# A change to a kernel

A Trainium2 kernel in Tile. Each change is traced through the code before it is run; then its result is given, and at the end why.

## The inputs

From the reference program:

~~~python
D_MODEL = 1024
BATCH = 1
SEQ = 512
DEPTH = 2
DEC_BATCH = 8
DEC_SEQ = 16
PAST_LEN = 128
CHUNK = 64
N_META = 16
D_MIX = D_MODEL
DQK = 64
DVA = 2 * DQK
W_A = D_MIX // 2
H_A = W_A // DVA
C_CONV = D_MIX // 4
CONV_W = 31
DK_C = 64
DV_C = 64
H_C = (D_MIX // 4) // DV_C
D_FF = 2816
FFN_CONV_W = 3
N_BUCKETS = 32
MAX_DIST = 128
Q_BLOCK = 128
REC_BLOCK = 16
EPS = 1e-6
NEG = -1e30
IN_SIZES = (H_A * 2 * DQK, H_A * 2 * DQK, W_A, 2 * C_CONV, H_C * DK_C, H_C * DV_C, H_C * DK_C, H_C * DV_C)
IN_COLS = sum(IN_SIZES)
kernel_name = "hymba_diffattn_conformer_hgrn2_stream"
_drawn_inputs = setup_inputs
def setup_inputs(seed: int = 0) -> dict:
    key = jax.random.key(seed)
    ks = jax.random.split(key, 40)
    def nrm(k, shape, s):
        return jax.random.normal(k, shape, jnp.float32) * s
    return {
        'x_prompt': nrm(ks[0], (BATCH, SEQ, D_MODEL), 1.0),
        'x_sample': nrm(ks[1], (DEC_BATCH, DEC_SEQ, D_MODEL), 1.0),
        'cache_k': nrm(ks[2], (DEPTH, DEC_BATCH, PAST_LEN, H_A, 2, DQK), 1.0),
        'cache_v': nrm(ks[3], (DEPTH, DEC_BATCH, PAST_LEN, H_A, DVA), 1.0),
        'state_conv': nrm(ks[4], (DEPTH, DEC_BATCH, CONV_W - 1, C_CONV), 0.5),
        'state_hgrn': nrm(ks[5], (DEPTH, DEC_BATCH, H_C, DK_C, DV_C), 0.3),
        'state_ffn': nrm(ks[6], (DEPTH, DEC_BATCH, FFN_CONV_W - 1, D_FF), 0.7),
        'meta_tokens': nrm(ks[7], (N_META, D_MODEL), 1.0),
        'rel_bias': nrm(ks[8], (N_BUCKETS, H_A), 0.5),
        'g_mix': 1.0 + nrm(ks[9], (DEPTH, D_MODEL), 0.02),
        'w_in': nrm(ks[10], (DEPTH, D_MODEL, IN_COLS), D_MODEL ** -0.5),
        'g_q': 1.0 + nrm(ks[11], (DEPTH, DQK), 0.02),
        'g_k': 1.0 + nrm(ks[12], (DEPTH, DQK), 0.02),
        'lam_q1': nrm(ks[13], (DEPTH, DQK), 0.1),
        'lam_k1': nrm(ks[14], (DEPTH, DQK), 0.1),
        'lam_q2': nrm(ks[15], (DEPTH, DQK), 0.1),
        'lam_k2': nrm(ks[16], (DEPTH, DQK), 0.1),
        'g_diff': 1.0 + nrm(ks[17], (DEPTH, W_A), 0.02),
        'conv_w': nrm(ks[18], (DEPTH, CONV_W, C_CONV), CONV_W ** -0.5),
        'conv_b': nrm(ks[19], (DEPTH, C_CONV), 0.02),
        'ln_g': 1.0 + nrm(ks[20], (DEPTH, C_CONV), 0.02),
        'ln_b': nrm(ks[21], (DEPTH, C_CONV), 0.02),
        'lb_logits': nrm(ks[22], (DEPTH, H_C * DK_C), 0.5),
        'g_hgrn': 1.0 + nrm(ks[23], (DEPTH, H_C * DV_C), 0.02),
        'w_out': nrm(ks[24], (DEPTH, D_MIX, D_MODEL), D_MIX ** -0.5),
        'g_ffn': 1.0 + nrm(ks[25], (DEPTH, D_MODEL), 0.02),
        'w_up': nrm(ks[26], (DEPTH, D_MODEL, 2 * D_FF), D_MODEL ** -0.5),
        'ffn_conv_w': nrm(ks[27], (DEPTH, FFN_CONV_W, D_FF), FFN_CONV_W ** -0.5),
        'ffn_conv_b': nrm(ks[28], (DEPTH, D_FF), 0.02),
        'w_down': nrm(ks[29], (DEPTH, D_FF, D_MODEL), D_FF ** -0.5),
        'g_final': 1.0 + nrm(ks[30], (D_MODEL,), 0.02),
    }
def setup_inputs(seed=0):
    import zlib
    import numpy as np
    out = dict(_drawn_inputs(seed))
    spreads = {}
    factors = {'g_q': 3.919,
     'g_k': 2.912,
     'g_diff': 4.077,
     'conv_b': 3.295,
     'ln_g': 6.049,
     'ln_b': 6.304,
     'g_hgrn': 7.573,
     'ffn_conv_b': 4.15,
     'g_final': 2.77}
    for name, (base, spread) in spreads.items():
        noise = np.random.default_rng([zlib.crc32(name.encode()), seed]).standard_normal(out[name].shape)
        drawn = base * np.exp(spread * noise) if base else spread * noise
        out[name] = __import__('jax').numpy.asarray(drawn.astype(out[name].dtype))
    for name, factor in factors.items():
        out[name] = (out[name] * factor).astype(out[name].dtype)
    return out
~~~

## The kernel

This version passes the check below. Parts that the changes do not touch are left out, as marked.

~~~python
import math
from contextlib import ExitStack
import numpy as np
import concourse.bass as bass
import concourse.tile as tile
from concourse import mybir
from concourse._compat import with_exitstack
F32 = mybir.dt.float32
F32R = mybir.dt.float32r
I32 = mybir.dt.int32
AF = mybir.ActivationFunctionType
ALU = mybir.AluOpType
AX = mybir.AxisListType
D = 1024
NM = 16
TP = 528
NS = 8
SL = 16
T = 656
HC = 328
PAST = 128
DFF = 2816
NFF = 22
CW = 31
EPS = 1e-6
NEG = -1e30
LS = 656
NSLOT = 57
NDMA = 12
TPS = 2
NU = 3
FE = 2
NR = 4
QES = (0, 0)
NPG = 2
PARTS = (((0, 4), (4, 6), (10, 6), (16, 6)), ((0, 6), (6, 6), (12, 6), (18, 4)))
DOWN = (((11, 4.7), (53, 5), (95, 4.7)), ((25, 5.2), (67, 5.2), (109, 3)))
SPLIT = ((3, 8, 24, 38, 49, 66, 83, 91, 108, 122, 133), (3, 8, 21, 50, 58, 63, 88, 98, 105, 126, 133))
FR = 15
BK = 24
ORDER = "k0 q0 v0 z0 i0 c0 b0 b1 a0 a1 z1 k1 v1 q1 i1 c1 k2 q2 v2 g1 g0 k3 q3 v3"
NW = 4
CA, CB, CC = ((0, 328), (328, 656)), ((12, 334), (334, 656)), ((16, 336), (336, 656))
NE = 7
WA = 2
CF = ((16, 400), (400, 656))
YP = ((1, 4), (1, 4))
LEVELS = (1, 2, 4, 8, 16, 32, 64)
KORD = [4, 5, 6, 7, 0, 1, 2, 3]
COLS, NCOL = {}, 0
# ... lines 51 to 55 left out
NGAIN = 52
def constants():
# ... lines 58 to 62 left out
    for h in LEVELS[1:]:
        s, j = idx[:, None], np.arange(64)[None, :]
        mk.append((s // (2 * h) == j // h) & (s % (2 * h) < h))
    cst["mk"] = np.concatenate(mk, axis=1)
    cst["sm"] = idx[:, None] // 16 == np.arange(8)[None, :]
# ... lines 68 to 81 left out
def pack(x):
    x = {k: np.asarray(v) for k, v in x.items()}
    cst, onehot = constants()
    def ch(a):
        return a.reshape(-1, 128).T
    small = dict(cst)
    for nm, src in (("g_mix", "g_mix"), ("g_ffn", "g_ffn"), ("g_fin", "g_final"), ("g_hgrn", "g_hgrn"), ("ln_g", "ln_g"),
                    ("g_diff", "g_diff"), ("ln_b", "ln_b"), ("conv_b", "conv_b"), ("lb", "lb_logits"),
                    ("ffn_b", "ffn_conv_b"), ("cvw", "conv_w"), ("fcw", "ffn_conv_w")):
        small[nm] = ch(x[src])
    small["g_q"] = np.concatenate([x["g_q"].T, x["g_q"].T])
    small["g_k"] = np.concatenate([x["g_k"].T, x["g_k"].T])
# ... lines 94 to 102 left out
    def blk(w, order=None):
        l, k, n = w.shape
        w = w.reshape(l, k // 128, 128, n // 128, 128)
        if order is not None:
            w = w[:, order]
        return w.transpose(0, 3, 2, 1, 4).reshape(l, n // 128, 128, k)
# ... lines 109 to 113 left out
OUTS = [("y", (8, 128, T - NM)), ("k", (2, 4, 128, T)), ("v", (2, 4, 128, T)), ("conv", (2, 2, 128, 270)),
        ("hgrn_p", (2, 2, 128, 64)), ("hgrn_s", (2, 2, 128, NS * 64)), ("ffn", (2, 128, NFF * 18))]
def unpack(r):
    y = r["y"].reshape(D, T - NM).T
    k = r["k"].transpose(0, 3, 1, 2).reshape(2, T, 4, 2, 64)
    v = r["v"].transpose(0, 3, 1, 2)
    conv = r["conv"].reshape(2, 256, 9, 30).transpose(0, 2, 3, 1)
    hp = r["hgrn_p"].reshape(2, 1, 4, 64, 64)
    hs = r["hgrn_s"].reshape(2, 4, 64, NS, 64).transpose(0, 3, 1, 2, 4)
    ffn = r["ffn"].reshape(2, 128, NFF, 9, 2).transpose(0, 3, 4, 2, 1).reshape(2, 9, 2, DFF)
    out = (y[:TP - NM].reshape(1, 512, D), y[TP - NM:].reshape(NS, SL, D),
           k[:, :TP].reshape(2, 1, TP, 4, 2, 64), v[:, :TP].reshape(2, 1, TP, 4, 128), conv[:, :1], hp, ffn[:, :1],
           k[:, TP:].reshape(2, NS, SL, 4, 2, 64), v[:, TP:].reshape(2, NS, SL, 4, 128), conv[:, 1:], hs, ffn[:, 1:])
    return tuple(np.ascontiguousarray(a) for a in out)
def dims(ap, *d, off=0):
    return bass.AP(ap.tensor, ap.offset + off, [list(ap.ap[0])] + [list(x) for x in d])
@with_exitstack
def trunk_kernel(ctx: ExitStack, tc: tile.TileContext, i: dict, o: dict, depth: int = 2):
    nc = tc.nc
    ctx.enter_context(nc.allow_non_contiguous_dma(reason="head and state slices"))
    const = ctx.enter_context(tc.tile_pool(name="const", bufs=1))
    wraw = ctx.enter_context(tc.tile_pool(name="wraw", bufs=NR))
    wsp = ctx.enter_context(tc.tile_pool(name="wsp", bufs=NW))
    wcb = ctx.enter_context(tc.tile_pool(name="wcb", bufs=NU))
    slots = ctx.enter_context(tc.tile_pool(name="slots", bufs=NSLOT))
    evs = ctx.enter_context(tc.tile_pool(name="evs", bufs=NE))
    small = ctx.enter_context(tc.tile_pool(name="small", bufs=8))
    psd = ctx.enter_context(tc.tile_pool(name="psd", bufs=3, space=bass.MemoryType.PSUM))
    psb = ctx.enter_context(tc.tile_pool(name="psb", bufs=5, space=bass.MemoryType.PSUM))
    V, A, G, PE = nc.vector, nc.scalar, nc.gpsimd, nc.tensor
    def S(name, dt=F32):
        return slots.tile([128, T], dt, tag="S", name=name)
    def SE(name):
        return evs.tile([128, 674], F32, tag="E", name=name)
    def PB(name):
        return psb.tile([128, 512], F32, tag="b", name=name)
    def PD(name):
        return psd.tile([128, 512], F32, tag="d", name=name)
    turn_ = {"n": 0}
    def PX(name):
        turn_["n"] += 1
        return (PD, PB, PB, PD, PB, PB, PD, PB)[turn_["n"] % 8](name)
    QE = [(A.copy, V.tensor_copy, G.tensor_copy)[n] for n in QES]
    HV = [slice(0, HC), slice(HC, T)]
    cst = const.tile([128, NCOL], F32, name="cst")
    xs = [S(f"x{m}") for m in range(8)]
    xdr = tc.dram_tile([8, 128, T], F32, name="x_scr")
    def sm_(name):
        c, w = COLS[name]
        return cst[:, c:c + w]
    ident, b64 = sm_("id"), sm_("b64")
    def mask(n):
        c = COLS["mk"][0] + (n - 1) * 64
        return cst[:, c:c + 64]
    onesd = const.tile([128, 3, 128], F32, name="onesd")
    for n, val in enumerate((1.0 / D, 1.0 / 128, 1.0 / 256)):
        G.memset(onesd[:, n], val)
    epsb = const.tile([128, 1], F32, name="epsb")
    G.memset(epsb, EPS)
    warm = const.tile([128, 1], F32, name="warm")
    A.activation(out=warm, in_=epsb, func=AF.Square)
# ... lines 175 to 177 left out
    V.tensor_scalar(out=gs, in0=gs, scalar1=-0.5, scalar2=None, op0=ALU.mult)
    def par(name, k):
        c = COLS[name][0] + k
        return cst[:, c:c + 1]
    cvw = sm_("cvw")
    fcw = sm_("fcw").rearrange("p (l n) -> p l n", l=2)
    neglam = const.tile([128, 2], F32, name="neglam")
    cvec = const.tile([128, 2], F32, name="cvec")
    lb = const.tile([128, 2, 2], F32, name="lb")
    omlb = const.tile([128, 2, 2], F32, name="omlb")
    gdl = const.tile([128, 8], F32, name="gdl")
    BS8 = const.tile([96, 4, 144], F32, name="BS8")
    scr = tc.dram_tile([4, 128, LS], F32, name="bias_scr")
    def setup():
# ... lines 192 to 199 left out
        lsum = const.tile([128, 2, 2], F32, name="lsum")
        V.tensor_reduce(out=lsum, in_=lprod, op=ALU.add, axis=AX.X)
        lexp = const.tile([128, 2, 2], F32, name="lexp")
        A.activation(out=lexp, in_=lsum, func=AF.Exp)
        V.tensor_tensor(out=neglam, in0=lexp[:, 1], in1=lexp[:, 0], op=ALU.subtract)
# ... lines 205 to 210 left out
        lbe = const.tile([128, 2, 2], F32, name="lbe")
        lbt = const.tile([128, 2], F32, name="lbt")
        lbl = sm_("lb").rearrange("p (l t) -> p l t", l=2)
        V.tensor_tensor(out=lbt, in0=lbl[:, 0], in1=lbl[:, 1], op=ALU.max)
        for l in range(2):
            V.tensor_tensor(out=lbe[:, l], in0=lbl[:, l], in1=lbt, op=ALU.subtract)
        A.activation(out=lbe, in_=lbe, func=AF.Exp)
        V.tensor_tensor(out=lbt, in0=lbe[:, 0], in1=lbe[:, 1], op=ALU.add)
        V.reciprocal(out=lbt, in_=lbt)
        V.memset(lb[:, 0], 0.0)
        V.tensor_tensor(out=lb[:, 1], in0=lbe[:, 1], in1=lbt, op=ALU.mult)
        V.tensor_scalar(out=omlb, in0=lb, scalar1=-1.0, scalar2=1.0, op0=ALU.mult, op1=ALU.add)
# ... lines 223 to 225 left out
        relb = const.tile([32, 4], F32, name="relb")
# ... lines 227 to 230 left out
        V.tensor_scalar(out=rb[:32, :512].rearrange("p (h n) -> p h n", h=4), in0=dims(relb, (1, 4), (0, 128)), scalar1=8.0,
                        scalar2=None, op0=ALU.mult)
        for h in range(4):
            fs = S(f"fs{h}")
            for c in range(2):
                ps = PB(f"bps{h}{c}")
                PE.matmul(ps[:, :HC], lhsT=rb[:32, h * 128:(h + 1) * 128], rhs=oh[:32, HV[c]], start=True, stop=True)
                A.copy(fs[:, HV[c]], ps[:, :HC])
            nc.sync.dma_start(out=scr[h], in_=fs[:, :LS])
        for s3 in range(3):
# ... lines 241 to 244 left out
    qx = [const.tile([128, 9, 2, 16], F32, name=f"qx{n}") for n in range(2)]
    for t in qx:
        G.memset(t, 0.0)
    GPW = 2 + TP + NS * 18
    def norm_r(ones, srcs, nm, cc=CA):
        r = S(f"r_{nm}")
        t = S(f"rt_{nm}")
        for c, (a, b) in enumerate(cc):
            ps = PB(f"np_{nm}{c}")
            n = b - a
            for j, s in enumerate(srcs):
                PE.matmul(ps[:, :n], lhsT=ones, rhs=s[:, a:b], start=j == 0, stop=j == len(srcs) - 1)
            A.activation(out=r[:, a:b], in_=ps[:, :n], func=AF.Abs_reciprocal_sqrt, bias=epsb, scale=1.0)
            A.activation(out=t[:, a:b], in_=r[:, a:b], func=AF.Square)
            V.scalar_tensor_tensor(out=t[:, a:b], in0=ps[:, :n], scalar=EPS, in1=t[:, a:b], op0=ALU.add, op1=ALU.mult)
        a, b = cc[0][0], cc[-1][1]
        V.scalar_tensor_tensor(out=r[:, a:b], in0=t[:, a:b], scalar=-3.0, in1=r[:, a:b], op0=ALU.add, op1=ALU.mult)
        return r
    start = {"on": False}
    def seq(ins):
        if start["on"]:
            tc.keep_in_program_order(ins)
            start[ins.ins.engine] = ins.ins
    def split(src, g, nm, a=0):
        hi = S(f"hi_{nm}", F32R)
        lo = S(f"lo_{nm}", F32R)
        if g is None:
            A.copy(hi[:, a:T], src[:, a:T])
            V.tensor_tensor(out=lo[:, a:T], in0=src[:, a:T], in1=hi[:, a:T].bitcast(F32), op=ALU.subtract)
        else:
            seq(A.activation(out=hi[:, a:T], in_=src[:, a:T], func=AF.Identity, scale=g))
            seq(V.scalar_tensor_tensor(out=lo[:, a:T], in0=src[:, a:T], scalar=g, in1=hi[:, a:T].bitcast(F32), op0=ALU.mult,
                                       op1=ALU.subtract))
        return hi, lo
    def w_load(w, k0, kt, parts=None):
        raw = wraw.tile([128, 8, 128], F32, tag="raw", name="raw")
        for a, b in parts or ((0, kt),):
            nc.sync.dma_start(out=raw[:, a:b], in_=w[:, (k0 + a) * 128:(k0 + b) * 128].rearrange("p (k n) -> p k n", n=128))
        return raw
    def unit_s(name):
        return S(name, F32R)[:, :512].rearrange("p (k n) -> p k n", n=128)
    def w_split(raw, kt, a=0, own=False):
        half = 4 if kt in (4, 8) else 3
        units = []
        while a < kt:
# ... lines 290 to 292 left out
            else:
                hi = wsp.tile([128, 4, 128], F32R, tag="whi", name="whi")
                lo = wsp.tile([128, 4, 128], F32R, tag="wlo", name="wlo")
            seq(A.copy(hi[:, :n], raw[:, a:a + n]))
            seq(V.tensor_tensor(out=lo[:, :n], in0=raw[:, a:a + n], in1=hi[:, :n].bitcast(F32), op=ALU.subtract))
            units += [(hi, lo, m) for m in range(n)]
            a += n
        return units
    def weights(w, k0, kt, own=False):
        return w_split(w_load(w, k0, kt), kt, 0, own)
    def mm3(ps, unit, rr, ab, first, last):
        whi, wlo, n = unit
        hi, lo = rr
        a, b = ab
        for j, (ww, r) in enumerate(((whi, hi), (whi, lo), (wlo, hi))):
            PE.matmul(ps[:, :b - a], lhsT=ww[:, n], rhs=r[:, a:b], start=first and j == 0, stop=last and j == 2)
    def gemm1(units, ks, rhs, nm, ab, P=PD):
        ps = P(f"d_{nm}")
        for k in range(len(ks)):
            mm3(ps, units[k], rhs[ks[k]], ab, k == 0, k == len(ks) - 1)
        return ps
    def gemm(units, ks, rhs, nm, cc=CA, P=PD):
        return [gemm1(units, ks, rhs, f"{c}_{nm}", cc[c], P) for c in range(2)]
    def gemm_group(unit_lists, ks, rhs, nm, cc=CA):
        ps = [[PD(f"e0_{nm}"), PD(f"e1_{nm}")], [PD(f"e2_{nm}"), PB(f"e3_{nm}")], [PB(f"e4_{nm}"), PB(f"e5_{nm}")]]
        last = len(ks) - 1
        for k in range(len(ks)):
            for m, units in enumerate(unit_lists):
                for c in range(2):
                    mm3(ps[m][c], units[k], rhs[ks[k]], cc[c], k == 0, k == last)
        return ps
    def evict_r(ps, r, nm):
        t = SE(nm)
        for c, (a, b) in enumerate(CA):
            V.tensor_tensor(out=t[:, a:b], in0=ps[c][:, :b - a], in1=r[:, a:b], op=ALU.mult)
        return t
    sq_acc = {}
    def sq_add(m, ab=(0, T), E=None):
        a, b = ab
        sq = S(f"sq{m}")
        seq(A.activation(out=sq[:, a:b], in_=xs[m][:, a:b], func=AF.Square))
        if m == 0:
            sq_acc["t"] = sq
        else:
            t = sq_acc["t"]
            seq((E or (V if m == 7 else G)).tensor_tensor(out=t[:, a:b], in0=t[:, a:b], in1=sq[:, a:b], op=ALU.add))
    def add_x(m, ps, cc=CA):
        for c, (a, b) in enumerate(cc):
            V.tensor_tensor(out=xs[m][:, a:b], in0=ps[c][:, :b - a], in1=xs[m][:, a:b], op=ALU.add)
    def x_out(m):
        nc.sync.dma_start(out=xdr[m], in_=xs[m][:, :T])
    def x_in(m, xsrc):
        xs[m] = S(f"x{m}")
        nc.sync.dma_start(out=xs[m][:, :T], in_=xsrc[m])
    def tok_major(src, nm):
        ps = PB(f"tm_{nm}")
        for j in range(4):
            PE.transpose(ps[:, j * 128:(j + 1) * 128], src[:, j * 128:(j + 1) * 128], ident)
        ps2 = PB(f"tm2_{nm}")
        PE.transpose(ps2[:, :128], src[:, 528:656], ident)
        PE.transpose(ps2[:16, 128:256], src[:, 512:528], ident)
        t = S(f"tok_{nm}")
        A.copy(t[:, :512], ps)
        A.copy(t[:, 512:640], ps2[:, :128])
        t2 = small.tile([16, 128], F32, tag="tok2", name="tok2", bufs=2)
        A.copy(t2, ps2[:16, 128:256])
        return t, t2
    def attention(l, h, got, mix):
        def norm_qk(e, nm, gn, sq):
            rr = norm_r(b64, [sq], f"{nm}n{l}{h}")
            V.scalar_tensor_tensor(out=e[:, :T], in0=e[:, :T], scalar=par(gn, l), in1=rr[:, :T], op0=ALU.mult, op1=ALU.mult)
        def square(e, nm):
            sq = S(f"{nm}sq{l}{h}")
            A.activation(out=sq[:, :T], in_=e[:, :T], func=AF.Square)
            return sq
        while ("k", h) not in got:
            yield
        k = got["k", h]
        E8 = S(f"E8{l}{h}")
        nc.sync.dma_start(out=E8[:, :TP], in_=bass.AP(scr.tensor, scr.offset + h * 128 * LS + 127, [[LS - 1, 128], [1, TP]]))
        G.memset(E8[0:64, 464:528], NEG)
        sq = square(k, "k")
        yield
        norm_qk(k, "k", "g_k", sq)
        while ("q", h) not in got:
            yield
        q = got["q", h]
        sq = square(q, "q")
        yield
        norm_qk(q, "q", "g_q", sq)
        nc.sync.dma_start(out=o["k"][l, h], in_=k[:, :T])
        while ("v", h) not in got:
            yield
        vt, vt2 = tok_major(got["v", h], f"v{l}{h}")
        nc.sync.dma_start(out=o["v"][l, h], in_=got["v", h][:, :T])
        oh_ = S(f"oh{l}{h}")
        P, AT = {}, {}
        def scores(t):
            nk = 144 + 128 * t
            q0 = 16 + 128 * t
            mx = small.tile([128, 4], F32, tag="mx", name="mx")
            sm = small.tile([128, 2], F32, tag="sm", name="sm")
            p = [S(f"p{c}_{l}{h}{t}") for c in range(2)]
            nn = 1 if t < 3 else 2
            w = nk // nn
            ps = PB(f"sc{l}{h}{t}") if t == 0 else None
            for c in range(2):
                for n in range(nn):
                    if t > 0:
                        ps, o0 = PB(f"sc{l}{h}{t}{c}{n}"), 0
                    else:
                        o0 = c * 256
                    PE.matmul(ps[:, o0:o0 + w], lhsT=q[64 * c:64 * c + 64, q0:q0 + 128],
                              rhs=k[64 * c:64 * c + 64, n * w:(n + 1) * w], start=True, stop=True)
                    V.tensor_tensor_reduce(out=p[c][:, n * w:(n + 1) * w], in0=ps[:, o0:o0 + w],
                                           in1=E8[:, TP - nk + n * w:TP - nk + (n + 1) * w], op0=ALU.add, op1=ALU.max,
                                           accum_out=mx[:, n * 2 + c:n * 2 + c + 1], scale=0.125, scalar=-3.0e38)
            if nn == 2:
                V.tensor_tensor(out=mx[:, 0:2], in0=mx[:, 0:2], in1=mx[:, 2:4], op=ALU.max)
            V.tensor_scalar(out=mx[:, 0:2], in0=mx[:, 0:2], scalar1=-1.0, scalar2=None, op0=ALU.mult)
            for c in range(2):
                A.activation(out=p[c][:, :nk], in_=p[c][:, :nk], func=AF.Exp, bias=mx[:, c:c + 1], scale=1.0,
                             accum_out=sm[:, c:c + 1])
            V.reciprocal(out=sm, in_=sm)
            V.tensor_tensor(out=sm[:, 1:2], in0=sm[:, 1:2], in1=neglam[:, l:l + 1], op=ALU.mult)
            G.tensor_scalar(out=p[0][:, :nk], in0=p[0][:, :nk], scalar1=sm[:, 0:1], scalar2=0.0, op0=ALU.mult, op1=ALU.add)
            V.scalar_tensor_tensor(out=p[0][:, :nk], in0=p[1][:, :nk], scalar=sm[:, 1:2], in1=p[0][:, :nk], op0=ALU.mult,
                                   op1=ALU.add)
            P[t] = p[0]
        def turn(t):
            nk = 144 + 128 * t
            p = P.pop(t)
            aT = S(f"aT{l}{h}{t}")
            ps = PB(f"aTp{l}{h}{t}")
            for j in range(t + 1):
                PE.transpose(ps[:, j * 128:(j + 1) * 128], p[:, j * 128:(j + 1) * 128], ident)
            ps2 = PB(f"aTq{l}{h}{t}")
            PE.transpose(ps2[:16, :128], p[:, nk - 16:nk], ident)
            A.copy(aT[:, :(t + 1) * 128], ps[:, :(t + 1) * 128])
            A.copy(aT[:16, 512:640], ps2[:16, :128])
            AT[t] = aT
        def pv(t):
            q0 = 16 + 128 * t
            aT = AT.pop(t)
            po = PB(f"po{l}{h}{t}")
            for j in range(t + 1):
                PE.matmul(po[:, :128], lhsT=vt[:, j * 128:(j + 1) * 128], rhs=aT[:, j * 128:(j + 1) * 128], start=j == 0,
                          stop=False)
            if t < 3:
                PE.matmul(po[:, :128], lhsT=vt[:16, (t + 1) * 128:(t + 2) * 128], rhs=aT[:16, 512:640], start=False, stop=True)
            else:
                PE.matmul(po[:, :128], lhsT=vt2, rhs=aT[:16, 512:640], start=False, stop=True)
            A.copy(oh_[:, q0:q0 + 128], po[:, :128])
        x = qx[h % 2]
        kp, vp = [], []
        def past(nm, lst):
            for g in range(2):
                t = S(f"{nm}{l}{h}{g}")
                nc.sync.dma_start(out=t[:, :512], in_=i[nm][l, h, :, g * 512:(g + 1) * 512])
                lst.append(t)
        sv = {}
        def s_scores():
            ps = PB(f"ss{l}{h}")
            for s in range(9):
                g, s3 = s // 3, s % 3
                kk = min(s, 7)
                own = k[:, 528 + 16 * s:544 + 16 * s] if s < 8 else k[:, 0:16]
                out = ps[32 * s3:32 * s3 + 32, g * 144:g * 144 + 144]
                lq = x[:, s].rearrange("p c t -> p (c t)")
                PE.matmul(out[:, :128], lhsT=lq, rhs=kp[kk // 4][:, (kk % 4) * 128:(kk % 4) * 128 + 128], start=True, stop=True)
                PE.matmul(out[:, 128:], lhsT=lq, rhs=own, start=True, stop=True)
            pw = S(f"pw{l}{h}")
            pwv = pw[:96, :432].rearrange("p (g n) -> p g n", g=3)
            psv = ps[:96, :432].rearrange("p (g n) -> p g n", g=3)
            V.tensor_tensor(out=pwv, in0=psv, in1=dims(BS8[:, h], (0, 3), (1, 144)), op=ALU.add)
            V.memset(pwv[64:96, 2, :128], NEG)
            mx = small.tile([128, 3], F32, tag="mx3", name="mx3")
            sm = small.tile([128, 3], F32, tag="sm3", name="sm3")
            V.tensor_reduce(out=mx[:96], in_=pwv, op=ALU.max, axis=AX.X)
            V.tensor_scalar(out=mx[:96], in0=mx[:96], scalar1=-0.125, scalar2=None, op0=ALU.mult)
            for g in range(3):
                A.activation(out=pwv[:, g], in_=pwv[:, g], func=AF.Exp, bias=mx[:96, g:g + 1], scale=0.125,
                             accum_out=sm[:96, g:g + 1])
            V.reciprocal(out=sm[:96], in_=sm[:96])
            V.tensor_scalar(out=sm[:96], in0=sm[:96], scalar1=cvec[:96, l:l + 1], scalar2=None, op0=ALU.mult)
            selw = S(f"selw{l}{h}")[:96, :288].rearrange("p (g n) -> p g n", g=3)
            for g in range(3):
                V.tensor_scalar(out=selw[:, g], in0=sm_("sel")[:96], scalar1=sm[:96, g:g + 1], scalar2=None, op0=ALU.mult)
            po = S(f"pown{l}{h}")
            pov = po[:96, :384].rearrange("p (g s k) -> p g s k", g=3, s=8)
            for g in range(3):
                V.tensor_tensor(out=pov[:, g], in0=dims(pw[:96, g * 144 + 128:], (0, 8), (1, 16)),
                                in1=dims(sm_("own")[:96, 8 * g:], (1, 8), (0, 16)), op=ALU.mult)
            sv.update(pwv=pwv, po=po, selw=selw)
        def s_turn():
            pwv, po, selw = sv["pwv"], sv["po"], sv["selw"]
            ps = PB(f"sa{l}{h}")
            for g in range(3):
                n = 3 if g < 2 else 2
                PE.matmul(ps[:, g * 96:g * 96 + 32 * n], lhsT=pwv[:, g, :128], rhs=selw[:, g, :32 * n], start=True, stop=True)
                PE.matmul(ps[:, 256 + g * 48:256 + g * 48 + 16 * n], lhsT=po[:96, g * 128:(g + 1) * 128],
                          rhs=selw[:, g].rearrange("p (s t) -> p s t", t=32)[:, :n, :16], start=True, stop=True)
            PE.matmul(ps[:16, 384:400], lhsT=pwv[:, 2, 128:144], rhs=selw[:, 2, 64:80], start=True, stop=True)
            a = S(f"sA{l}{h}")
            A.copy(a[:, :384], ps[:, :384])
            A.copy(a[:16, 384:400], ps[:16, 384:400])
            sv["a"] = a
        def s_pv():
            a = sv["a"]
            ps = PB(f"so{l}{h}")
            for s in range(8):
                PE.matmul(ps[32 * (s % 4):32 * (s % 4) + 32, (s // 4) * 128:(s // 4) * 128 + 128], lhsT=a[:, s * 32:(s + 1) * 32],
                          rhs=vp[s // 4][:, (s % 4) * 128:(s % 4) * 128 + 128], start=True, stop=True)
            t = S(f"sot{l}{h}")
            A.copy(t[:, :256], ps[:, :256])
            sv["t"] = t
        def s_out():
            a, t = sv["a"], sv["t"]
            ps = PB(f"sp{l}{h}")
            PE.matmul(ps[:, :128], lhsT=vt[:, 512:640], rhs=a[:, 256:384], start=True, stop=True)
            PE.matmul(ps[:, 128:144], lhsT=vt[:16, 0:128], rhs=a[:16, 384:400], start=True, stop=True)
            for g in range(2):
                PE.transpose(ps[:, 256 + g * 128:384 + g * 128], t[:, g * 128:(g + 1) * 128], ident)
            A.copy(oh_[:, 528:656], ps[:, :128])
            A.copy(oh_[:, 0:16], ps[:, 128:144])
            os_ = oh_[:, 528:656].rearrange("p (s t) -> p s t", s=8)
            V.tensor_tensor(out=os_, in0=ps[:, 256:512].rearrange("p (s t) -> p s t", s=8)[:, :, :16], in1=os_, op=ALU.add)
        scores(3)
        for c in range(2):
            pr = slice(64 * c, 64 * c + 64)
            G.tensor_copy(x[pr, :8, c], q[pr, 528:656].rearrange("p (s t) -> p s t", s=8))
            G.tensor_copy(x[pr, 8, c], q[pr, 0:16])
        yield
        scores(2)
        yield
        turn(3)
        scores(1)
        past("cache_k", kp)
        yield
        pv(3)
        turn(2)
        s_scores()
        yield
        scores(0)
        turn(1)
        pv(2)
        s_turn()
        past("cache_v", vp)
        yield
        turn(0)
        pv(1)
        s_pv()
        yield
        pv(0)
        s_out()
        sq = square(oh_, "o")
        yield
        rr = norm_r(onesd[:, 1], [sq], f"on{l}{h}")
        V.tensor_tensor(out=oh_[:, :T], in0=oh_[:, :T], in1=rr[:, :T], op=ALU.mult)
        mix[h] = oh_, gdl[:, 4 * l + h:4 * l + h + 1]
    def conv(l, t, got, accs):
        while ("gb", t) not in got or ("ga", t) not in got:
            yield
        ga, gb = got["ga", t], got["gb", t]
        A.activation(out=gb[:, :T], in_=gb[:, :T], func=AF.Sigmoid)
        u = S(f"u{l}{t}")
        ust = S(f"us{l}{t}")[:, :NS * 46].rearrange("p (s n) -> p s n", s=8)
        nc.sync.dma_start(out=ust[:, :, 0:30], in_=i["state_conv"][l, t].rearrange("p (s n) -> p s n", s=8))
        G.memset(u[:, 0:30], 0.0)
        V.tensor_tensor(out=u[:, 30:30 + TP], in0=ga[:, :TP], in1=gb[:, :TP], op=ALU.mult)
        V.tensor_tensor(out=ust[:, :, 30:46], in0=ga[:, TP:T].rearrange("p (s n) -> p s n", s=8),
                        in1=gb[:, TP:T].rearrange("p (s n) -> p s n", s=8), op=ALU.mult)
        cc = S(f"cvc{l}{t}")
        A.copy(cc[:, :30], u[:, TP:TP + 30])
        G.tensor_copy(cc[:, 30:270].rearrange("p (s n) -> p s n", s=8), ust[:, :, 16:46])
        nc.sync.dma_start(out=o["conv"][l, t], in_=cc[:, :270])
        yield
        acc, acc2 = S(f"cva{l}{t}"), S(f"cvb{l}{t}")
        def tap(j):
            wj = cvw[:, l * 62 + j * 2 + t:l * 62 + j * 2 + t + 1]
            return wj, u[:, j:j + TP], ust[:, :, j:j + 16]
        def halves(a):
            return a[:, :TP], a[:, TP:T].rearrange("p (s n) -> p s n", s=8)
        NV = CW - NDMA
        dma_at = {n * NV // NDMA: n for n in range(NDMA)}
        sums = [acc2, S(f"cvd{l}{t}")]
        for j in range(NV):
            wj, up, us_ = tap(j)
            ap_, as_ = halves(acc)
            if j == 0:
                cb = par("conv_b", 2 * l + t)
                V.tensor_scalar(out=ap_, in0=up, scalar1=wj, scalar2=cb, op0=ALU.mult, op1=ALU.add)
                V.tensor_scalar(out=as_, in0=us_, scalar1=wj, scalar2=cb, op0=ALU.mult, op1=ALU.add)
            else:
                V.scalar_tensor_tensor(out=ap_, in0=up, scalar=wj, in1=ap_, op0=ALU.mult, op1=ALU.add)
                V.scalar_tensor_tensor(out=as_, in0=us_, scalar=wj, in1=as_, op0=ALU.mult, op1=ALU.add)
            if j in dma_at:
                n = dma_at[j]
                wj, up, us_ = tap(NV + n)
                dst = sums[n] if n < 2 else S(f"cvt{l}{j}{t}")
                dp, ds = halves(dst)
                A.activation(out=dp, in_=up, func=AF.Copy, scale=wj)
                A.activation(out=ds, in_=us_, func=AF.Copy, scale=wj)
                if n >= 2:
                    G.dma_start(out=sums[n % 2][:, :T], in_=dst[:, :T], accum_op=ALU.add)
# ... lines 598 to 602 left out
    def conv_norm(l, accs, mix):
# ... lines 604 to 613 left out
        for t in range(2):
            sq = S(f"cvq{l}{t}")
            A.activation(out=sq[:, :T], in_=acc[t][:, :T], func=AF.Square)
            sqs.append(sq)
        yield
        rr = norm_r(onesd[:, 2], sqs, f"ln{l}")
        for t in range(2):
            V.tensor_tensor(out=acc[t][:, :T], in0=acc[t][:, :T], in1=rr[:, :T], op=ALU.mult)
            A.activation(out=acc[t][:, :T], in_=acc[t][:, :T], func=AF.Silu, bias=par("ln_b", 2 * l + t),
                         scale=par("ln_g", 2 * l + t))
            mix[4 + t] = acc[t], None
    def hgrn(l, p, got, mix):
        while ("z", p) not in got:
            yield
        z = got["z", p]
        f = S(f"f{l}{p}")
        kk = z
        A.activation(out=f[:, :T], in_=z[:, :T], func=AF.Sigmoid)
        A.activation(out=kk[:, :T], in_=z[:, :T], func=AF.Sigmoid, scale=-1.0)
        if l > 0:
            V.tensor_scalar(out=f[:, :T], in0=f[:, :T], scalar1=omlb[:, l, p:p + 1], scalar2=lb[:, l, p:p + 1],
                            op0=ALU.mult, op1=ALU.add)
            V.tensor_scalar(out=kk[:, :T], in0=kk[:, :T], scalar1=omlb[:, l, p:p + 1], scalar2=None, op0=ALU.mult)
        while ("i", p) not in got:
            yield
        iv = got["i", p]
        vt = S(f"hvt{l}{p}")
        ps = PB(f"hvp{l}{p}")
        for c in range(4):
            PE.transpose(ps[:, c * 128:(c + 1) * 128], iv[:, 16 + 128 * c:144 + 128 * c], ident)
        ps2 = PB(f"hvq{l}{p}")
        PE.transpose(ps2[:, :128], iv[:, 528:656], ident)
        PE.transpose(ps2[:16, 128:256], iv[:, 0:16], ident)
        A.copy(vt[:, :512], ps)
        A.copy(vt[:, 512:640], ps2[:, :128])
        vm = small.tile([16, 128], F32, tag="vm", name="vm", bufs=2)
        A.copy(vm, ps2[:16, 128:256])
        while ("qc", p) not in got:
            yield
        q = got["qc", p]
        att, qos = [], []
        atm = small.tile([16, 2, 16], F32, tag="atm", name="atm", bufs=2)
        def later(x, h):
            return x.rearrange("p (b two t) -> p b two t", two=2, t=h)[:, :, 1]
        def spread(n):
            h = LEVELS[n]
            lo_, n_ = (0, T) if h <= 8 else (16, 512)
            for hh, eng in enumerate(QE):
                pr = slice(64 * hh, 64 * hh + 64)
                eng(qos[n % 2][pr, hh * HC:hh * HC + n_ // 2].rearrange("p (b t) -> p b t", t=h), later(q[pr, lo_:lo_ + n_], h))
        def level(n):
            h = LEVELS[n]
            mk, qo = mask(n).bitcast(I32), qos[n % 2]
            m0 = 8 if h <= 8 else 0
            both = lambda j, n: dims(qo[:, j:], (HC, 2), (1, n))
            ps = PB(f"hl{l}{p}{n}")
# ... lines 670 to 672 left out
            if h <= 8:
                ps2 = PB(f"hm{l}{p}{n}")
                PE.matmul(ps2[:, :128], lhsT=kk[:, 528:656], rhs=both(264, 64), start=True, stop=True)
                PE.matmul(ps2[:16, 128:144], lhsT=kk[:, 0:16], rhs=both(0, 8), start=True, stop=True)
            for hh in range(2):
                V.copy_predicated(out=later(att[hh][:, :512], h), mask=dims(mk, (0, 4), (1, 64)),
                                  data=dims(ps[:, 64 * hh:], (128, 4), (1, 64)))
                if h <= 8:
                    V.copy_predicated(out=later(att[hh][:, 512:640], h), mask=mk, data=ps2[:, 64 * hh:64 * hh + 64])
                    V.copy_predicated(out=later(atm[:, hh], h), mask=mk[:16, :8], data=ps2[:16, 128 + 8 * hh:136 + 8 * hh])
        prod = S(f"hpr{l}{p}")
        V.tensor_tensor(out=prod[:, :T], in0=q[:, :T], in1=kk[:, :T], op=ALU.mult)
        V.tensor_tensor(out=q[:, :T], in0=q[:, :T], in1=f[:, :T], op=ALU.mult)
        even, odd = (lambda a: dims(a, (2, HC))), (lambda a: dims(a, (2, HC), off=1))
        prod2 = S(f"hps{l}{p}")
        V.tensor_tensor(out=prod2[:, :HC], in0=even(kk), in1=odd(q), op=ALU.mult)
# ... lines 689 to 694 left out
        ps = PB(f"hd{l}{p}2")
        PE.matmul(ps[:, :HC], lhsT=b64, rhs=prod2[:, :HC], start=True, stop=True)
        V.scalar_tensor_tensor(out=prod2[:, :HC], in0=ps[:, :HC], scalar=64.0, in1=even(iv), op0=ALU.mult, op1=ALU.mult)
        V.tensor_tensor(out=odd(od), in0=odd(od), in1=prod2[:, :HC], op=ALU.add)
        totals = {1: f[:, :T]}
        for n, h in enumerate(LEVELS):
            if n == 0:
                for hh in range(2):
                    qos.append(S(f"qo{l}{p}{hh}"))
                    G.memset(qos[hh], 0.0)
            elif n == 1:
                for hh in range(2):
                    att.append(S(f"att{l}{p}{hh}"))
                    G.memset(att[hh][:, :640], 0.0)
                G.memset(atm, 0.0)
            if n > 0:
                level(n)
            lo_, n_ = (0, T) if h <= 8 else (16, 512)
            nb = n_ // (2 * h)
            tv = totals[h].rearrange("p (b two) -> p b two", two=2)
            qv = q[:, lo_:lo_ + n_].rearrange("p (b two t) -> p b two t", b=nb, two=2)
            kv = kk[:, lo_:lo_ + n_].rearrange("p (b two t) -> p b two t", b=nb, two=2)
            nt = S(f"tot{l}{p}{h}") if h <= 2 else small.tile([128, nb], F32, tag=f"tot{nb}", name="tot", bufs=2)
# ... lines 718 to 726 left out
            if h == 8:
                t16 = nt
                totals[16] = nt[:, 1:33]
            else:
                totals[2 * h] = nt[:, :nb]
            if h == 32:
# ... lines 733 to 737 left out
        ps = PB(f"hkp{l}{p}")
        for c in range(4):
            PE.transpose(ps[:, c * 128:(c + 1) * 128], kk[:, 16 + 128 * c:144 + 128 * c], ident)
        ps2 = PB(f"hkq{l}{p}")
        PE.transpose(ps2[:, :128], kk[:, 528:656], ident)
        PE.transpose(ps2[:16, 128:256], kk[:, 0:16], ident)
        A.copy(kt[:, :512], ps)
        A.copy(kt[:, 512:640], ps2[:, :128])
        km = small.tile([16, 128], F32, tag="km", name="km", bufs=2)
        A.copy(km, ps2[:16, 128:256])
        otok = small.tile([128, 128], F32, tag="otok", name="otok", bufs=2)
        smask = sm_("sm")
        vxs = []
        for hh in range(2):
# ... lines 752 to 760 left out
            G.tensor_tensor(out=vx[:, :512].rearrange("p (s v) -> p s v", s=8),
                            in0=dims(vt[:, 512 + 64 * hh:], (0, 8), (1, 64)), in1=dims(smask, (1, 8), (0, 64)), op=ALU.mult)
            vxs.append(vx)
        sall = S(f"hsall{l}{p}")[:, :640].rearrange("p (c n) -> p c n", c=5)
        G.memset(sall, 0.0)
# ... lines 766 to 768 left out
        ps = PB(f"hsc{l}{p}")
        for c in range(4):
            cs = slice(c * 128, (c + 1) * 128)
            PE.matmul(ps[:, cs], lhsT=kt[:, cs], rhs=vt[:, cs], start=True, stop=True)
        for hh in range(2):
            pr = slice(64 * hh, 64 * hh + 64)
# ... lines 775 to 790 left out
        V.tensor_tensor(out=s1[:, :512], in0=s1[:, :512], in1=pst, op=ALU.add)
        nc.sync.dma_start(out=o["hgrn_s"][l, p], in_=s1[:, :512])
        yield
        po = PB(f"ho{l}{p}")
        for c in range(4):
            cs = slice(c * 128, (c + 1) * 128)
            for hh in range(2):
                pr = slice(64 * hh, 64 * hh + 64)
                PE.matmul(po[pr, cs], lhsT=vt[:, c * 128 + 64 * hh:c * 128 + 64 * hh + 64], rhs=att[hh][:, cs],
                          start=True, stop=False, skip_group_check=True)
            PE.matmul(po[:, cs], lhsT=sall[:, c], rhs=q[:, 16 + 128 * c:144 + 128 * c], start=False, stop=True,
                      skip_group_check=True)
        pq = PB(f"hq{l}{p}")
        for hh in range(2):
            pr = slice(64 * hh, 64 * hh + 64)
            PE.matmul(pq[pr, :128], lhsT=vt[:, 512 + 64 * hh:576 + 64 * hh], rhs=att[hh][:, 512:640], start=True,
                      stop=False, skip_group_check=True)
        PE.matmul(pq[:, :128], lhsT=otok, rhs=ident, start=False, stop=True, skip_group_check=True)
        for hh in range(2):
            pr = slice(64 * hh, 64 * hh + 64)
            PE.matmul(pq[pr, 128:144], lhsT=vm[:, pr], rhs=atm[:, hh], start=True, stop=True, skip_group_check=True)
        oc = S(f"hoc{l}{p}")
        V.tensor_tensor(out=oc[:, 16:528], in0=po, in1=od[:, 16:528], op=ALU.add)
        V.tensor_tensor(out=oc[:, 528:656], in0=pq[:, :128], in1=od[:, 528:656], op=ALU.add)
        V.tensor_tensor(out=oc[:, 0:16], in0=pq[:, 128:144], in1=od[:, 0:16], op=ALU.add)
        sq = S(f"hsq{l}{p}")
        A.activation(out=sq[:, :T], in_=oc[:, :T], func=AF.Square)
        while ("gc", p) not in got:
            yield
        gc = got["gc", p]
        A.activation(out=gc[:, :T], in_=gc[:, :T], func=AF.Silu)
        yield
        rr = norm_r(b64, [sq], f"hn{l}{p}")
        V.tensor_tensor(out=oc[:, :T], in0=oc[:, :T], in1=rr[:, :T], op=ALU.mult)
        V.scalar_tensor_tensor(out=oc[:, :T], in0=oc[:, :T], scalar=par("g_hgrn", 2 * l + p), in1=gc[:, :T], op0=ALU.mult,
                               op1=ALU.mult)
        mix[6 + p] = oc, None
    def ffn_state(l):
        gpast = S(f"gpast{l}")[:, :NFF * 16]
        nc.sync.dma_start(out=gpast, in_=i["state_ffn"][l])
        return gpast.rearrange("p (f n) -> p f n", f=NFF)
    def combos(ra, rb):
        raw = dict(a1=ra[:, :4], a2=ra[:, 4:], b1=rb[:, :4], b2=rb[:, 4:])
        def comb(x, y, op):
            t = wcb.tile([128, 4, 128], F32, tag="wcb", name="wcb")
            G.tensor_tensor(out=t, in0=x, in1=y, op=op)
            return t
        def unit(x):
            hi = wsp.tile([128, 4, 128], F32R, tag="whi", name="whi")
            lo = wsp.tile([128, 4, 128], F32R, tag="wlo", name="wlo")
            A.copy(hi, x)
            V.tensor_tensor(out=lo, in0=x, in1=hi.bitcast(F32), op=ALU.subtract)
            return [(hi, lo, m) for m in range(4)]
# ... lines 844 to 852 left out
    def strassen(wa, wb, tm, nm, w, dst, done):
        st, uu = {}, {}
        def u(n):
            if not st:
                st[0] = S(f"us_{nm}")
            return st[0][:, :w] if n % 2 == 0 else st[0][:, HC:HC + w]
        def put(i, c, ps, u):
            for out, a, b, v in dst(i, c):
                V.tensor_tensor(out=out, in0=v(ps[:, a:b]), in1=v(u[:, a:b]), op=ALU.add)
        def add(n, ps, x):
            uu[n] = u(n)
            V.tensor_tensor(out=uu[n], in0=ps[:, :w], in1=x, op=ALU.add)
        def take(n, ps):
            if n == 0:
                uu[0] = u(0)
                A.copy(uu[0], ps[:, :w])
            elif n == 1:
                put(0, 0, ps, uu[0])
# ... lines 871 to 876 left out
            elif n == 5:
                add(3, ps, uu[1])
                put(1, 1, ps, uu[2])
                done(1)
            else:
                put(0, 1, ps, uu[3])
                done(0)
        units, un, res = [], {}, {}
        def step(n):
            def prep():
                if n == 0:
                    units.append(combos(w_load(wa, 0, 8), w_load(wb, 0, 8)))
                un[n] = next(units[0])
            def mul():
                ps = res[n] = PX(f"d_{nm}{n}")
                for k in range(4):
                    mm3(ps, un[n][k], tm[k][n], (0, w), k == 0, k == 3)
            return 1, prep, mul, lambda: take(n, res.pop(n))
        return [step(n) for n in range(7)]
    def factors(l, r, cc):
        (a0, a1), (b0, b1) = cc
        w = a1 - a0
        src = []
        for k in range(4):
            for m in (k, k + 4):
# ... lines 902 to 910 left out
            G.tensor_tensor(out=t2, in0=b22, in1=t1, op=ALU.subtract)
            src.append((b11, b21, t2, t3, t4, t1, b22))
        out = [[] for k in range(4)]
        for n in range(7):
            for k in range(4):
                b11, b21, t2, t3, t4, t1, b22 = src[k]
                if n == 1:
                    G.tensor_tensor(out=t3, in0=b22, in1=xs[k][:, b0:b1], op=ALU.subtract)
                    G.tensor_tensor(out=t4, in0=b21, in1=t2, op=ALU.subtract)
                x = src[k][n]
                t = S(f"fh{l}{k}{n}", F32R)
                hi, lo = t[:, :w], t[:, HC:HC + w]
                A.copy(hi, x)
                V.tensor_tensor(out=lo, in0=x, in1=hi.bitcast(F32), op=ALU.subtract)
                out[k].append((hi, lo))
            yield out
    def by_stream(x):
        return x.rearrange("p (s n) -> p s n", s=8)
    def gate_in(l, ft, gpast, a0):
        g = SE(f"gp{l}{ft}")
        if a0 == 0:
            G.memset(g[:, 0:2], 0.0)
        gs = by_stream(g[:, 2 + TP:])
        G.tensor_copy(gs[:, :, 0:2], by_stream(gpast[:, ft]))
        return g, gs
# ... lines 936 to 941 left out
        A.activation(out=a[:, a0:n], in_=g[:, 2 + a0:2 + n], func=AF.Identity, bias=par("ffn_b", l * NFF + ft), scale=fw(2))
        def tap(j):
            V.scalar_tensor_tensor(out=a[:, a0:n], in0=g[:, j + a0:j + n], scalar=fw(j), in1=a[:, a0:n], op0=ALU.mult,
                                   op1=ALU.add)
            if j == 0:
                A.activation(out=a[:, a0:n], in_=a[:, a0:n], func=AF.Gelu_apprx_tanh)
# ... lines 948 to 953 left out
    same = lambda x: x
    def gate_dst(g, gs, cc):
        (c0, c1), (d0, d1) = cc
        n0 = TP - d0
        return [[(g[:, 2 + c0:2 + c1], 0, c1 - c0, same)],
                [(g[:, 2 + d0:2 + TP], 0, n0, same), (gs[:, :, 2:18], n0, n0 + 128, by_stream)]]
    ks8 = list(range(8))
    for l in range(depth):
# ... lines 962 to 1003 left out
        def advance(gens):
            for g in list(gens):
                try:
                    next(g)
                except StopIteration:
                    gens.remove(g)
# ... lines 1010 to 1062 left out
        def plain_gate(ft, ps):
            g, gs_ = gate_in(l, ft, gpast, a0)
            for c, dd in enumerate(gate_dst(g, gs_, cx)):
                for out, a, b, v in dd:
                    V.tensor_tensor(out=out, in0=v(ps[c][:, a:b]), in1=v(r[:, cx[c][0] + a:cx[c][0] + b]), op=ALU.mult)
            gates[ft] = gate_out(l, ft, g, gs_, gout, a0)
# ... lines 1069 to 1087 left out
        def up_gate(p):
            fts = (2 * p, 2 * p + 1)
            gg = {}
            def dst(n, c):
                if n not in gg:
                    gg[n] = gate_in(l, fts[n], gpast, a0)
                return gate_dst(*gg[n], cx)[c]
            def done(n):
                gates[fts[n]] = gate_out(l, fts[n], *gg[n], gout, a0, later)
            return strassen(wu[fts[0]], wu[fts[1]], tm, f"g{l}{p}", cw, dst, done)
# ... lines 1098 to 1100 left out
            def dst(n, c):
                if n not in vv:
                    vv[n] = S(f"gv{l}{fts[n]}")
                return [(vv[n][:, cx[c][0]:cx[c][1]], 0, cw, same)]
            def done(n):
                ft, v = fts[n], vv[n]
                a, av = gates.pop(ft)
                G.tensor_tensor(out=v[:, a0:TP], in0=v[:, a0:TP], in1=a[:, a0:TP], op=ALU.mult)
                vs_ = by_stream(v[:, TP:T])
                G.tensor_tensor(out=vs_, in0=vs_, in1=av, op=ALU.mult)
                vals[ft] = v
            return strassen(wu[NFF + fts[0]], wu[NFF + fts[1]], tm, f"v{l}{p}", cw, dst, done)
        def val_split(ft):
            gts[ft] = split(vals.pop(ft), None, f"g{l}{ft}", a0)
        def down(n, last=False):
            f0, nf = PARTS[l][n]
            ks = list(range(f0, f0 + nf))
            un, res = {}, {}
            def step(m):
                def prep():
                    un[m] = weights(wd[m], f0, nf)
                    if last:
                        x_in(m, xdr)
                def mul():
                    res[m] = gemm(un.pop(m), ks, gts, f"dn{l}{n}{m}", cy, PX)
                def take():
                    if not last:
                        d = S(f"dd{l}{n}{m}")
                        for ps, (a, b) in zip(res.pop(m), cy):
                            A.copy(d[:, a:b], ps[:, :b - a])
                        G.dma_start(out=xdr[m][:, a0:T], in_=d[:, a0:T], accum_op=ALU.add)
                    else:
                        add_x(m, res.pop(m), cy)
                        sq_add(m, E=V)
                        hs.append(split(xs[m], par("g_mix", 8 * (l + 1) + m), f"h{l + 1}{m}"))
                        x_out(m)
# ... lines 1137 to 1140 left out
        parts = [down(n) for n in range(3)]
        def split_at(n):
            for p, at in enumerate(SPLIT[l]):
                if at == n:
                    steps.append((0, None, None, lambda p=p: later.extend(
                        [lambda ft=ft: val_split(ft) for ft in (2 * p, 2 * p + 1)])))
# ... lines 1147 to 1210 left out
def kernel(**inputs):
# ... lines 1212 to 1215 left out
    for name, a in pack(inputs).items():
        arrays[f"in_{name}"] = a
        ins[name] = nc.dram_tensor(f"in_{name}", a.shape, mybir.dt.from_np(a.dtype), kind="ExternalInput").ap()
    for name, shape in OUTS:
        outs[name] = nc.dram_tensor(f"out_{name}", shape, F32, kind="ExternalOutput").ap()
# ... lines 1221 to 1225 left out
~~~

## The check

Each version is built for the chip and then run in the instruction-level simulator with its race detector on. The run must end, and the outputs must be finite and agree with the reference within bounds. A version can fail by a data race, a semaphore race, a deadlock, NaN or inf, wrong values, a read of memory that it has not written, or a refusal by the build. The simulator fills memory that was never written with NaN and refuses most reads of bytes that still belong to an earlier tile. Tile gives a tile its slot at its first write; tiles of one tag take their slots in the order in which the code first writes them, while other ready work may be reordered; a deadlock over slots is found when the kernel is built.

## Change 1, to the kernel above

~~~diff
--- before.py
+++ after.py
@@ -347,10 +347,10 @@
     def tok_major(src, nm):
         ps = PB(f"tm_{nm}")
         for j in range(4):
-            PE.transpose(ps[:, j * 128:(j + 1) * 128], src[:, j * 128:(j + 1) * 128], ident)
+            PE.transpose(ps[:, j * 128:(j + 1) * 128], src[:, 16 + j * 128:144 + j * 128], ident)
         ps2 = PB(f"tm2_{nm}")
         PE.transpose(ps2[:, :128], src[:, 528:656], ident)
-        PE.transpose(ps2[:16, 128:256], src[:, 512:528], ident)
+        PE.transpose(ps2[:16, 128:256], src[:, 0:16], ident)
         t = S(f"tok_{nm}")
         A.copy(t[:, :512], ps)
         A.copy(t[:, 512:640], ps2[:, :128])
@@ -395,18 +395,18 @@
             p = [S(f"p{c}_{l}{h}{t}") for c in range(2)]
             nn = 1 if t < 3 else 2
             w = nk // nn
-            ps = PB(f"sc{l}{h}{t}") if t == 0 else None
-            for c in range(2):
-                for n in range(nn):
-                    if t > 0:
-                        ps, o0 = PB(f"sc{l}{h}{t}{c}{n}"), 0
-                    else:
-                        o0 = c * 256
-                    PE.matmul(ps[:, o0:o0 + w], lhsT=q[64 * c:64 * c + 64, q0:q0 + 128],
+            one = PB(f"sc{l}{h}{t}") if t == 0 else None
+            parts = []
+            for n in range(nn):
+                for c in range(2):
+                    ps = one[:, c * 256:c * 256 + w] if t == 0 else PB(f"sc{l}{h}{t}{c}{n}")[:, :w]
+                    PE.matmul(ps, lhsT=q[64 * c:64 * c + 64, q0:q0 + 128],
                               rhs=k[64 * c:64 * c + 64, n * w:(n + 1) * w], start=True, stop=True)
-                    V.tensor_tensor_reduce(out=p[c][:, n * w:(n + 1) * w], in0=ps[:, o0:o0 + w],
-                                           in1=E8[:, TP - nk + n * w:TP - nk + (n + 1) * w], op0=ALU.add, op1=ALU.max,
-                                           accum_out=mx[:, n * 2 + c:n * 2 + c + 1], scale=0.125, scalar=-3.0e38)
+                    parts.append((n, c, ps))
+            for n, c, ps in parts:
+                V.tensor_tensor_reduce(out=p[c][:, n * w:(n + 1) * w], in0=ps,
+                                       in1=E8[:, TP - nk + n * w:TP - nk + (n + 1) * w], op0=ALU.add, op1=ALU.max,
+                                       accum_out=mx[:, n * 2 + c:n * 2 + c + 1], scale=0.125, scalar=-3.0e38)
             if nn == 2:
                 V.tensor_tensor(out=mx[:, 0:2], in0=mx[:, 0:2], in1=mx[:, 2:4], op=ALU.max)
             V.tensor_scalar(out=mx[:, 0:2], in0=mx[:, 0:2], scalar1=-1.0, scalar2=None, op0=ALU.mult)
@@ -419,30 +419,29 @@
             V.scalar_tensor_tensor(out=p[0][:, :nk], in0=p[1][:, :nk], scalar=sm[:, 1:2], in1=p[0][:, :nk], op0=ALU.mult,
                                    op1=ALU.add)
             P[t] = p[0]
+        aTm = S(f"aTm{l}{h}")
         def turn(t):
-            nk = 144 + 128 * t
             p = P.pop(t)
             aT = S(f"aT{l}{h}{t}")
             ps = PB(f"aTp{l}{h}{t}")
             for j in range(t + 1):
-                PE.transpose(ps[:, j * 128:(j + 1) * 128], p[:, j * 128:(j + 1) * 128], ident)
+                PE.transpose(ps[:, j * 128:(j + 1) * 128], p[:, 16 + j * 128:144 + j * 128], ident)
             ps2 = PB(f"aTq{l}{h}{t}")
-            PE.transpose(ps2[:16, :128], p[:, nk - 16:nk], ident)
+            PE.transpose(ps2[:16, :128], p[:, 0:16], ident)
             A.copy(aT[:, :(t + 1) * 128], ps[:, :(t + 1) * 128])
-            A.copy(aT[:16, 512:640], ps2[:16, :128])
+            A.copy(aTm[:16, t * 128:(t + 1) * 128], ps2[:16, :128])
             AT[t] = aT
+        po_ = {}
         def pv(t):
-            q0 = 16 + 128 * t
+            if not po_:
+                po_[0] = PB(f"po{l}{h}")
             aT = AT.pop(t)
-            po = PB(f"po{l}{h}{t}")
             for j in range(t + 1):
-                PE.matmul(po[:, :128], lhsT=vt[:, j * 128:(j + 1) * 128], rhs=aT[:, j * 128:(j + 1) * 128], start=j == 0,
-                          stop=False)
-            if t < 3:
-                PE.matmul(po[:, :128], lhsT=vt[:16, (t + 1) * 128:(t + 2) * 128], rhs=aT[:16, 512:640], start=False, stop=True)
-            else:
-                PE.matmul(po[:, :128], lhsT=vt2, rhs=aT[:16, 512:640], start=False, stop=True)
-            A.copy(oh_[:, q0:q0 + 128], po[:, :128])
+                PE.matmul(po_[0][:, t * 128:(t + 1) * 128], lhsT=vt[:, j * 128:(j + 1) * 128],
+                          rhs=aT[:, j * 128:(j + 1) * 128], start=j == 0, stop=False, skip_group_check=True)
+        def pv_meta():
+            PE.matmul(po_[0], lhsT=vt2, rhs=aTm[:16, :512], start=False, stop=True, skip_group_check=True)
+            A.copy(oh_[:, 16:528], po_[0])
         x = qx[h % 2]
         kp, vp = [], []
         def past(nm, lst):
@@ -510,7 +509,7 @@
             a, t = sv["a"], sv["t"]
             ps = PB(f"sp{l}{h}")
             PE.matmul(ps[:, :128], lhsT=vt[:, 512:640], rhs=a[:, 256:384], start=True, stop=True)
-            PE.matmul(ps[:, 128:144], lhsT=vt[:16, 0:128], rhs=a[:16, 384:400], start=True, stop=True)
+            PE.matmul(ps[:, 128:144], lhsT=vt2, rhs=a[:16, 384:400], start=True, stop=True)
             for g in range(2):
                 PE.transpose(ps[:, 256 + g * 128:384 + g * 128], t[:, g * 128:(g + 1) * 128], ident)
             A.copy(oh_[:, 528:656], ps[:, :128])
@@ -529,21 +528,22 @@
         scores(1)
         past("cache_k", kp)
         yield
-        pv(3)
         turn(2)
         s_scores()
         yield
         scores(0)
         turn(1)
-        pv(2)
         s_turn()
         past("cache_v", vp)
         yield
         turn(0)
+        pv(3)
+        pv(2)
+        s_pv()
+        yield
         pv(1)
-        s_pv()
-        yield
         pv(0)
+        pv_meta()
         s_out()
         sq = square(oh_, "o")
         yield
~~~

### Trace

1. The hunks, in order.
 - `tok_major`: the source columns move, so `t[:, :512]` holds tokens 16..527, `t2` holds tokens 0..15, and columns 512:640 still hold 528..655.
 - `scores`: all matmuls are issued before the reductions. There are four live `"b"` tiles at t=3, and at t=0 two halves of one bank.
 - `turn`: key blocks are shifted by 16. The 16 meta keys go to the new `"S"` tile `aTm`, columns t*128:(t+1)*128.
 - `pv`: one PSUM tile `po_[0]` serves all four query blocks, without a closing matmul. `pv_meta` adds the meta keys over 512 columns and evicts once.
 - `s_out`: `vt[:16, 0:128]` becomes `vt2`.
 - Schedule: `pv(3)` and `pv(2)` move later, and `pv_meta` follows `pv(0)`.

2. `tok_major`: do the slices cover the tokens? For j=0 the slice is 16:144, for j=1 it is 144:272, for j=3 it is 400:528. The meta slice is 0:16. All fit in the 656 columns, and outputs keep shapes [128,128] and [16,128]. `t2` is written by `A.copy(t2, ps2[:16, 128:256])` before its readers. The consumers must now treat vt block j as tokens 16+128j onward, which steps 4 and 5 test.

3. `scores`: are indices and banks right?
 - At t=3, nk=528, nn=2, w=264. The order (0,0),(0,1),(1,0),(1,1) takes four of the five `"b"` slots. `mx` columns n*2+c are 0, 1, 2, 3, so the fold `mx[:, 0:2]` against `mx[:, 2:4]` still pairs equal c.
 - At t=2, nk=400 in one bank each.
 - At t=0, w=144 and the halves are 0:144 and 256:400 of `one`. The second `start=True` clears bits for the bank but not data; each half is one complete matmul, so the first half survives.
 - Each reduction depends only on its own matmul, the bank and `E8`, so no reduction waits for a later tile of the group. Tile orders engines sharing a bank.
 This hunk computes the same scores.

4. `turn`: is every later-read byte of aT and aTm written? For t=3, j=0..3 transposes p columns 16:144 through 400:528, and nk=528. For t=0, j=0 reads 16:144 with nk=144. `A.copy(aT[:, :(t+1)*128], ...)` writes exactly the blocks `pv` reads. `aTm` is filled for t=3 at 384:512, t=2 at 256:384, t=1 at 128:256 and t=0 at 0:128, all before `pv_meta` in program order. Rows :16 of columns :512 are therefore complete. No unwritten read arises here.

5. Does the arithmetic pair keys with values? Row r of aT block j is token 16+128j+r, and vt block j row r is the same token. `vt2` row r and `aTm` row r are token r. For query block t the union is 0..143+128t, which is nk. In `s_out`, `a[:16, 384:400]` concerns tokens 0..15, now in `vt2`. If every addition happened, the sum would be correct.

6. Operand legality of `pv_meta`: lhsT is [16,128] at partition 0, rhs is [16,512] at partition 0, both fp32, and the output is 512 fp32, precisely one 2 KiB bank. The size is legal.

7. Does the shared bank keep its accumulation state? The lines are `start=j == 0, stop=False` in `pv` and `start=False, stop=True` in `pv_meta`. The Trainium skill's PSUM page says that a first-flag matmul clears the written bits (not data) over the whole 2 KiB bank in the quadrants it writes; a matmul without it adds where the bit is set and overwrites where clear. Every output here covers 128 partitions, hence all four quadrants. By hand:
 - `pv(3)`, j=0: clears the bank, writes columns 384:512, sets their bits. j=1..3 add. The partial sum is correct.
 - `pv(2)`, j=0: start clears the whole bank, columns 384:512 included, and sets 256:384. j=1,2 add.
 - `pv(1)`, j=0: clears again; only 128:256 become set. j=1 adds.
 - `pv(0)`, j=0: clears again; only 0:128 are set.
 - `pv_meta`: columns 0:128 add. Columns 128:512 have clear bits and are overwritten with the meta-key product alone.

8. Can another order rescue it? All these writes are on TensorE, whose matmuls complete in program order, and they share a bank. Any order of the four groups would leave only the last-started group's bits set. `skip_group_check=True` names a check to be skipped; nothing in it alters the start flag. By contrast, hgrn's `po` finishes block c (both `hh` starts, in different quadrants, then the `start=False` matmul) before block c+1 starts, so a later clear harms no open group. The finding stands: queries 16+128 through 527 lose their non-meta attention.

9. Size of the error: `A.copy(oh_[:, 16:528], po_[0])` carries three of four query blocks with only 16 keys' contribution. `norm_r(onesd[:, 1], ...)` then rescales by rms, which restores magnitude but not direction. Values stay finite: the overwritten data are products of written operands, and EPS guards the norm. This happens for each head and layer, and `mix[h]` feeds the output projection.

10. Can something stop earlier? `po_[0]` holds one `"b"` slot across one yield, leaving four. Four score tiles fit in those four, and each is released by its own reduction. `pv(3)` and `pv(2)` waiting longer keep more aT tiles alive, plus `aTm`, out of 57 `"S"` slots. The peak depends on the driver and on omitted code, so the total cannot be formed; a slot deadlock is possible but not shown. `vt2` uses a tag with `bufs=2` and was read in `pv(3)`; its last read is now in `pv_meta` and `s_out`, which likewise lengthens one lifetime without a shown cycle.

11. Ranking: the lost written bits in `po_[0]` are certain on every schedule that runs; slot exhaustion is only possible. The forecast is a run that ends with finite but wrong attention outputs, hence wrong final activations and second-layer caches.

Verdict before the run: it gives wrong values (chance of passing: 3 in 100).

### Result

The version failed with a data race.

~~~text
PsumBankConflict: PSUM bank conflict (core 0): PE WRITE(sc000_1123) and the earlier PE WRITE(sc000_1123) both use PSUM bank 7, partitions 0-31, and nothing orders them: the earlier instruction is PE instruction #509 and engine PE is only synchronized with PE instructions through #435. PSUM collision: two Tensor Engine matmuls from different row tiles (stationary operands at SBUF partitions 0 and 64, tiling mode 64x128) write the same PSUM bank quadrant (partitions 0-127 and 0-127) without ordering. The PE array runs different row tiles of one tiling mode concurrently; on trn2 this is NRT error 1004 (PSUM_COLLISION) at 4 or more fp32 columns per matmul and silently wrong sums at 1-2 columns.
Prior Instruction I-1124 :  PE Matmult wait:S[Activation_49]>=84 out=[dt.float32@sc000_1123_set:[[512, 128], [1, 144]]] in=[dt.float32@e00_457_set:[[674, 64], [1, 144]], dt.float32@e01_460_set+16:[[674, 64], [1, 128]]] start_tensor_calc=True stop_tensor_calc=True tile_size=(64, 128) tile_position=(0, 0) 
Current Instruction I-1125 :  PE Matmult out=[dt.float32@sc000_1123_set+256:[[512, 128], [1, 144]]] in=[dt.float32@e00_457_set+43136:[[674, 64], [1, 144]], dt.float32@e01_460_set+43152:[[674, 64], [1, 128]]] start_tensor_calc=True stop_tensor_calc=True tile_size=(64, 128) tile_position=(64, 0)  update:S[PE_49]+=2
~~~

## Trying a fix

The message: instruction 1125 writes sc000 from column 256 with stationary rows at partition 64, while 1124 writes the same bank from column 0 with rows at partition 0; PE is synchronized only through #435, and the earlier write is #509. Both are the t=0 scores, c=0 and c=1. Formerly the c=0 reduction read the bank between them, so the c=1 matmul waited. Change 1 issues both before any reduction, with `one` still shared. Disjoint columns do not separate row tiles. A repair can use separate banks; a `PB` tile per c, as at t>0, keeps the batching. The same bank-sharing slip, found in step 7, is in `pv`: `start=j == 0` clears the other open blocks' bits. Only the first matmul, t=3 and j=0, may start.

~~~diff
--- before.py
+++ after.py
@@ -396,9 +396,8 @@
             nn = 1 if t < 3 else 2
             w = nk // nn
-            one = PB(f"sc{l}{h}{t}") if t == 0 else None
             parts = []
             for n in range(nn):
                 for c in range(2):
-                    ps = one[:, c * 256:c * 256 + w] if t == 0 else PB(f"sc{l}{h}{t}{c}{n}")[:, :w]
+                    ps = PB(f"sc{l}{h}{t}{c}{n}")[:, :w]
                     PE.matmul(ps, lhsT=q[64 * c:64 * c + 64, q0:q0 + 128],
                               rhs=k[64 * c:64 * c + 64, n * w:(n + 1) * w], start=True, stop=True)
@@ -439,5 +438,5 @@
             for j in range(t + 1):
                 PE.matmul(po_[0][:, t * 128:(t + 1) * 128], lhsT=vt[:, j * 128:(j + 1) * 128],
-                          rhs=aT[:, j * 128:(j + 1) * 128], start=j == 0, stop=False, skip_group_check=True)
+                          rhs=aT[:, j * 128:(j + 1) * 128], start=t == 3 and j == 0, stop=False, skip_group_check=True)
         def pv_meta():
             PE.matmul(po_[0], lhsT=vt2, rhs=aTm[:16, :512], start=False, stop=True, skip_group_check=True)
~~~

Each row tile now writes its own bank. The start at t=3 is the tile's first write, so it comes first; later blocks find clear bits, overwrite once and then add, and `pv_meta` adds over all 512 columns. The t=0 scores need two of five "b" slots instead of one, each freed by its own reduction. A slot cycle with other generators is possible but unlikely, since the t=3 scores already take four and that version was built. Chance of passing: 87 in 100.

The patched version passed the check.

The pass confirms both repairs together, though not on a chip; no run tested the start-flag hunk alone. The patch cures the fault: separate banks remove the row-tile collision without ordering the two matmuls against each other, and one start leaves the other blocks' sums intact. It gives up the shared bank at t=0, so two "b" slots serve there instead of one. The batched reductions and the single eviction stay.

## Why change 1 failed

The deciding rule is stated by the message and by the PSUM page of the Trainium skill: different row tiles may not write one bank and quadrant at the same time, and software must order them. Before the change, Tile's ordering of two engines on one bank protected these lines through the `V.tensor_tensor_reduce` between the matmuls.

A chip is harmed too: 144 fp32 columns is above the 4 at which error 1004 was measured.

For `pv`, the zero-region rule decides: a start clears the bits of the whole bank in the quadrants written, so groups open together there allow a start on the first matmul alone.

The trace in hindsight. Step 3 went wrong. It saw "The second `start=True` clears bits for the bank but not data" and rested on "Tile orders engines sharing a bank". That covers two engines; both writers here are TensorE. It never looked at `lhsT=q[64 * c:64 * c + 64, ...]`, whose start partitions make two row tiles, nor at the reduction removed from between them. The diff printed both.

Step 8's "TensorE, whose matmuls complete in program order" does not prevent row tiles colliding; for `pv`, it was used only for the flags.

Steps 7 to 9 name a second fault, the repeated `start=j == 0` in one bank. By the skill's zero-region rule the reasoning holds, but the failing run stopped earlier and does not show it. The patched version starts once, at t=3 and j=0; its pass agrees with the reasoning but does not test the old flags alone. Step 11 called the lost written bits certain "on every schedule that runs", which the same rule supports. With no fault found in step 3, though, its forecast of a run that ends and the verdict of wrong values were false: the check stopped at the race.

To carry over. When a change moves the reads away from between matmuls that share a PSUM bank, compare the start partitions of their SBUF operands: different row tiles of one tiling mode in one bank and quadrant need an order between them or separate banks, even in disjoint columns.
